# A change to a kernel

A Trainium2 kernel in Tile. Each change is traced through the code before it is run; then its result is given, and at the end why.

## The inputs

From the reference program:

~~~python
D_MODEL = 2048
BATCH = 1
SEQ = 256
DEPTH = 1
N_SUB = 3
D_FF = 5632
POOL_WINDOWS = (2, 4, 8, 16)
POOL_GROUPS = len(POOL_WINDOWS)
POOL_GROUP_W = D_MODEL // 8
POOL_W = POOL_GROUPS * POOL_GROUP_W
HEAD_DIM = 64
N_HEADS = 16
N_KV_HEADS = 2
GQA_GROUP = N_HEADS // N_KV_HEADS
WINDOW = 128
BLK = 128
NUM_BUCKETS = 32
MAX_EXACT = NUM_BUCKETS // 2
REL_MAX_DIST = 128
EPS = 1e-6
NEG_INF = -1e30
IN_SPLITS = (POOL_W, N_HEADS * HEAD_DIM, N_KV_HEADS * HEAD_DIM, N_KV_HEADS * HEAD_DIM, D_MODEL, D_MODEL)
IN_W = sum(IN_SPLITS)
kernel_name = "hybrid_pool_swa_gated_macaron_block"
_drawn_inputs = setup_inputs
def setup_inputs(seed: int = 0) -> dict:
    key = jax.random.key(seed)
    ks = jax.random.split(key, 24)
    L = DEPTH
    def dense(k, shape, fan_in):
        return jax.random.normal(k, shape, jnp.float32) * (fan_in ** -0.5)
    def gain(k, shape, s=0.05):
        return 1.0 + s * jax.random.normal(k, shape, jnp.float32)
    return {
        "x": jax.random.normal(ks[0], (BATCH, SEQ, D_MODEL), jnp.float32),
        "c": jax.random.normal(ks[1], (BATCH, D_MODEL), jnp.float32),
        "w_ada": dense(ks[2], (L, D_MODEL, 3 * N_SUB * D_MODEL), D_MODEL),
        "b_ada": 0.02 * jax.random.normal(ks[3], (L, 3 * N_SUB * D_MODEL), jnp.float32),
        "g_ffn1": gain(ks[4], (L, D_MODEL)),
        "w_ffn1_gu": dense(ks[5], (L, D_MODEL, 2 * D_FF), D_MODEL),
        "w_ffn1_down": dense(ks[6], (L, D_FF, D_MODEL), D_FF),
        "g_mix": gain(ks[7], (L, D_MODEL)),
        "w_in": dense(ks[8], (L, D_MODEL, IN_W), D_MODEL),
        "pool_mix": dense(ks[9], (L, POOL_GROUPS, POOL_GROUP_W, POOL_GROUP_W), POOL_GROUP_W),
        "pool_scale": gain(ks[10], (L, POOL_W), 0.1),
        "w_pool_up": dense(ks[11], (L, POOL_W, D_MODEL), POOL_W),
        "q_gain": gain(ks[12], (L, HEAD_DIM)),
        "k_gain": gain(ks[13], (L, HEAD_DIM)),
        "sinks": jax.random.normal(ks[14], (L, N_HEADS), jnp.float32),
        "rel_bias": 0.5 * jax.random.normal(ks[15], (NUM_BUCKETS, N_HEADS), jnp.float32),
        "w_attn_up": dense(ks[16], (L, N_HEADS * HEAD_DIM, D_MODEL), N_HEADS * HEAD_DIM),
        "w_o": dense(ks[17], (L, D_MODEL, D_MODEL), D_MODEL),
        "g_ffn2": gain(ks[18], (L, D_MODEL)),
        "w_ffn2_gu": dense(ks[19], (L, D_MODEL, 2 * D_FF), D_MODEL),
        "w_ffn2_down": dense(ks[20], (L, D_FF, D_MODEL), D_FF),
    }
def setup_inputs(seed=0):
    import zlib
    import numpy as np
    out = dict(_drawn_inputs(seed))
    spreads = {}
    factors = {'g_ffn1': 2.735,
     'g_mix': 3.112,
     'q_gain': 8.0,
     'k_gain': 8.0,
     'sinks': 21.376,
     'g_ffn2': 3.079}
    for name, (base, spread) in spreads.items():
        noise = np.random.default_rng([zlib.crc32(name.encode()), seed]).standard_normal(out[name].shape)
        drawn = base * np.exp(spread * noise) if base else spread * noise
        out[name] = __import__('jax').numpy.asarray(drawn.astype(out[name].dtype))
    for name, factor in factors.items():
        out[name] = (out[name] * factor).astype(out[name].dtype)
    return out
~~~

## The kernel

This version passes the check below.

~~~python
from contextlib import ExitStack
import concourse.bass as bass
import concourse.tile as tile
from concourse import mybir
from concourse._compat import with_exitstack
from concourse.masks import make_identity
F32 = mybir.dt.float32
F32R = mybir.dt.float32r
BF16 = mybir.dt.bfloat16
AF = mybir.ActivationFunctionType
ALU = mybir.AluOpType
AX = mybir.AxisListType
P = 128
D = 2048
S = 256
T = S // P
DFF = 5632
KD = D // P
KF = DFF // P
NH, NKV, HD = 16, 2, 64
POOL_WINDOWS = (2, 4, 8, 16)
PW = 1024
GW = 256
EPS = 1e-6
NEG = -1e30
CW = 512
SW = 1024
NB = 32
TOE = 384
RAW = 6
T2 = 3
TAIL = 4
NS = 6
@with_exitstack
def trunk_layer(ctx, tc, x, c, w_ada, b_ada, g_ffn1, w_ffn1_gu, w_ffn1_down, g_mix, w_in,
                pool_mix, pool_scale, w_pool_up, q_gain, k_gain, sinks, rel_bias, w_attn_up,
                w_o, g_ffn2, w_ffn2_gu, w_ffn2_down, pool_w, onehot, out):
    nc = tc.nc
    pool = lambda name, bufs=1, **kw: ctx.enter_context(tc.tile_pool(name=name, bufs=bufs, **kw))
    const = pool("const")
    sb = pool("sb")
    ps = pool("ps", space=bass.MemoryType.PSUM)
    dram = pool("dram", space=bass.MemoryType.DRAM)
    uid = [0]
    def nm(s):
        uid[0] += 1
        return f"{s}_{uid[0]}"
    def t_(shape, tag, bufs=1, dt=F32):
        return sb.tile(list(shape), dt, tag=tag, bufs=bufs, name=nm(tag))
    cur, rr = [0], [0]
    def bank_at(i, shape):
        return ps.tile(list(shape), F32, tag=f"bank{i}", name=nm("bank"))
    def bank(shape=(P, CW)):
        rr[0] = (rr[0] + 1) % 4
        return bank_at((1 - cur[0]) * 4 + rr[0], shape)
    ident = const.tile([P, P], F32, name="ident")
    make_identity(nc, ident)
    ones_f = const.tile([P, P], F32, name="ones_f")
    nc.gpsimd.memset(ones_f, 1.0)
    ones = const.tile([P, P], F32R, name="ones")
    nc.vector.tensor_copy(ones, ones_f)
    c_row = t_([KD, P], "t2", T2)
    nc.sync.dma_start(c_row, c[0].rearrange("(k p) -> k p", p=P))
    cb = bank((P, KD))
    nc.tensor.transpose(cb, c_row, ident[:KD, :KD])
    cs = const.tile([P, KD], F32, name="cs")
    nc.scalar.activation(cs, cb, AF.Silu)
    ada_v = w_ada[0].rearrange("(k p) n -> p k n", p=P)
    mcol = const.tile([P, 9, KD], F32, name="mcol")
    gates = {}
    def acc_sum(b, a):
        w = a.shape[1]
        hi = t_([P, w], "t2", T2, F32R)
        lo = t_([P, w], "t2", T2, F32R)
        nc.scalar.copy(hi, a)
        nc.vector.tensor_tensor(lo, a, hi.bitcast(F32), ALU.subtract)
        nc.tensor.matmul(b, ones, hi, start=True, stop=False)
        nc.tensor.matmul(b, ones, lo, start=False, stop=True)
    def mod_col(j, b, c0):
        k, n = c0 // P, b.shape[1] // P
        d = t_([P, n, P], "t2", T2)
        nc.vector.tensor_tensor(d, b.rearrange("p (a q) -> p a q", a=n),
                                ident.unsqueeze(1).to_broadcast([P, n, P]), ALU.mult)
        m = mcol[:, j, k:k + n]
        nc.vector.tensor_reduce(m, d, AX.X, ALU.add)
        i, o = j // 3, j % 3
        bc = bcol[:, (2 * i + o) * KD + k:(2 * i + o) * KD + k + n]
        if o == 0:
            nc.vector.tensor_tensor(m, m, bc, ALU.add)
        else:
            nc.vector.scalar_tensor_tensor(out=m, in0=m, scalar=1.0, in1=bc, op0=ALU.add, op1=ALU.add)
            nc.vector.tensor_tensor(m, m, gcol[:, i * KD + k:i * KD + k + n], ALU.mult)
    def ada_item(j, c0, i, a):
        if i == 0:
            a.append(t_([P, SW], "acc", 2))
            if j % 3 == 2:
                nc.gpsimd.memset(a[0], 0.0)
                nc.sync.dma_start(a[0][0:1, :], b_ada[0:1, j * D + c0:j * D + c0 + SW])
        raw = t_([P, 2, SW], "raw", RAW)
        nc.sync.dma_start(raw, ada_v[:, 2 * i:2 * i + 2, j * D + c0:j * D + c0 + SW])
        for k in range(2):
            sc = cs[:, 2 * i + k:2 * i + k + 1]
            if i == k == 0 and j % 3 != 2:
                nc.vector.tensor_scalar_mul(a[0], raw[:, k, :], sc)
            else:
                nc.vector.scalar_tensor_tensor(out=a[0], in0=raw[:, k, :], scalar=sc, in1=a[0],
                                               op0=ALU.mult, op1=ALU.add)
        if i < 7:
            return
        for o in range(0, SW, CW):
            b = bank()
            acc_sum(b, a[0][:, o:o + CW])
            if j % 3 == 2:
                if j not in gates:
                    gates[j] = t_([P, D], "gate", 1)
                nc.scalar.activation(gates[j][:, c0 + o:c0 + o + CW], b, AF.Copy, scale=1.0 if j == 5 else 0.5)
            else:
                mod_col(j, b, c0 + o)
    side, sidec = [], [0, 0]
    def ada_side(js, rate):
        sidec[:] = [0, rate]
        for j, c0 in js:
            a = []
            side.extend(lambda j=j, c0=c0, i=i, a=a: ada_item(j, c0, i, a) for i in range(8))
    def flush():
        while side:
            side.pop(0)()
    class Set:
        def __init__(self, w, nk, cols, stat, flip=True):
            self.w, self.nk, self.stat = w, nk, stat
            c0, cw = self.cols = cols
            self.chunks = [(o, min(CW, cw - o)) for o in range(0, cw, CW)]
            if flip:
                cur[0] = 1 - cur[0]
            self.banks = [[bank_at(cur[0] * 4 + 2 * t + i, (P, w)) for i, (_, w) in enumerate(self.chunks)]
                          for t in range(T)]
        def load(self, k0, n):
            c0, cw = self.cols
            raw = t_([P, n, cw], "raw", RAW)
            nc.sync.dma_start(raw, self.w[k0 * P:(k0 + n) * P, c0:c0 + cw].rearrange("(k p) n -> p k n", p=P))
            return raw
        def prep(self, k, raw_k, extra=False, fine=False):
            c0, cw = self.cols
            if extra:
                wx = t_([P, 2, cw], "sg", 1, F32R)
                wh, wl = wx[:, 0, :], wx[:, 1, :]
            else:
                wh = t_([P, cw], "wh", 3, F32R)
                wl = t_([P, cw], "wl", 3, F32R)
            nc.scalar.copy(wh, raw_k)
            step = CW if fine else cw
            for o in range(0, cw, step):
                e = slice(o, o + step)
                nc.vector.tensor_tensor(wl[:, e], raw_k[:, e], wh[:, e].bitcast(F32), ALU.subtract)
            return k, wh, wl, self.stat(k)
        def mm(self, item, t, chunks=None, k0=0, k1=None):
            k, wh, wl, (hi, lo) = item
            first, last = k == k0, k == (self.nk if k1 is None else k1) - 1
            sl = slice(t * P, (t + 1) * P)
            ch = [(i, slice(*self.chunks[i])) for i in range(len(self.chunks))]
            ch = [(i, slice(o.start, o.start + o.stop)) for i, o in ch if chunks is None or i in chunks]
            for i, o in ch:
                nc.tensor.matmul(self.banks[t][i], hi[:, sl], wh[:, o], start=first, stop=False)
            for i, o in ch:
                nc.tensor.matmul(self.banks[t][i], lo[:, sl], wh[:, o], start=False, stop=False)
            for i, o in ch:
                nc.tensor.matmul(self.banks[t][i], hi[:, sl], wl[:, o], start=False, stop=last)
        def step(self, k, raw_k, k0=0, k1=None):
            item = self.prep(k, raw_k)
            for t in range(T):
                self.mm(item, t, None, k0, k1)
    def run(s, hooks=None, k0=0, k1=None):
        grp = min(2 * SW // s.cols[1], 4)
        k1 = s.nk if k1 is None else k1
        for ka in range(k0, k1, grp):
            n = min(grp, k1 - ka)
            raw = s.load(ka, n)
            for k in range(n):
                s.step(ka + k, raw[:, k, :])
                if hooks and (ka + k) in hooks:
                    hooks[ka + k]()
            sidec[0] += sidec[1]
            while side and sidec[0] >= 1:
                sidec[0] -= 1
                side.pop(0)()
        return s.banks
    def pair_T(src, f0, dst_fn):
        b = bank()
        for f in range(2):
            for t in range(T):
                nc.tensor.transpose(b[:, (2 * f + t) * P:(2 * f + t + 1) * P], src(t, f0 + f), ident)
        dst_fn(f0, b)
    ssq = const.tile([P, T, 5], F32, name="ssq")
    nc.gpsimd.memset(ssq, 2 * EPS)
    st = const.tile([P, 8, T], F32, name="st")
    def sumsq(t, n):
        junk = t_([P, CW], "junk", 1, BF16)
        nc.scalar.activation(junk, x_sb[:, t, n * CW:(n + 1) * CW], AF.Square, scale=(D / 2) ** -0.5,
                             accum_out=ssq[:, t, n:n + 1])
    def rsqrt2(v2, s0, r0, a):
        nc.scalar.activation(s0, v2, AF.Sqrt, scale=0.5)
        nc.vector.reciprocal(r0, s0)
        if v2.shape[1] == 1:
            nc.vector.scalar_tensor_tensor(out=a, in0=v2, scalar=r0, in1=r0, op0=ALU.mult, op1=ALU.mult)
        else:
            nc.vector.tensor_tensor(a, r0, r0, ALU.mult)
            nc.vector.tensor_tensor(a, a, v2, ALU.mult)
        nc.vector.tensor_scalar(a, a, -0.25, 1.5, ALU.mult, ALU.add)
    def rstd(t):
        v2, s0, r0, a = (st[:, i, t:t + 1] for i in range(4))
        nc.vector.tensor_reduce(v2, ssq[:, t, :], AX.X, ALU.add)
        rsqrt2(v2, s0, r0, a)
    def scaled(n, t):
        xn = t_([P, CW], "t2", T2)
        nc.vector.tensor_scalar(xn, x_sb[:, t, n * CW:(n + 1) * CW], st[:, 2, t:t + 1], st[:, 3, t:t + 1],
                                ALU.mult, ALU.mult)
        return xn
    def h_T(xn):
        b = bank()
        for f in range(4):
            nc.tensor.transpose(b[:, f * P:(f + 1) * P], xn[:, f * P:(f + 1) * P], ident)
        return b
    def h_mod(b, n, t, jb, hh, hl, fine=False, fs=range(4)):
        h = t_([P, 4, P], "t2", T2)
        ks = [(f, 4 * n + f) for f in fs]
        d = lambda k, w: (slice(None), slice(k, k + w), slice(t * P, (t + 1) * P))
        for f, k in ks:
            g_, b_, src = mcol[:, jb + 1, k:k + 1], mcol[:, jb, k:k + 1], b[:, f * P:(f + 1) * P]
            if fine and t == 0 and f % 2 == 0:
                nc.vector.tensor_scalar(h[:, f, :], src, g_, b_, ALU.mult, ALU.add)
            else:
                nc.scalar.activation(h[:, f, :], src, AF.Identity, scale=g_, bias=b_)
            if fine:
                nc.scalar.copy(hh[d(k, 1)], h[:, f:f + 1, :])
                nc.vector.tensor_tensor(hl[d(k, 1)], h[:, f:f + 1, :], hh[d(k, 1)].bitcast(F32), ALU.subtract)
        if not fine:
            e = d(4 * n, 4)
            nc.scalar.copy(hh[e], h)
            nc.vector.tensor_tensor(hl[e], h, hh[e].bitcast(F32), ALU.subtract)
    def h_tok(n, t, jb, hh, hl):
        h_mod(h_T(scaled(n, t)), n, t, jb, hh, hl)
    def new_h():
        return t_([P, KD, S], "hh", 1, F32R), t_([P, KD, S], "hl", 1, F32R)
    def split_stat(src, kept=None):
        cache = {}
        def halves(hi, lo, k, n):
            nc.scalar.copy(hi, src[:, k:k + n, :])
            nc.vector.tensor_tensor(lo, src[:, k:k + n, :], hi.bitcast(F32), ALU.subtract)
            return hi, lo
        def stat(k):
            ka = k - k % 2
            c = cache if kept is None or not 4 <= k < 4 + KD else kept[2]
            if ka not in c:
                n = min(2, src.shape[1] - ka)
                if c is cache:
                    hl_ = [t_([P, 2, S], tag, 2, F32R)[:, :n, :] for tag in ("sh", "sl")]
                else:
                    hl_ = [a[:, ka - 4:ka - 2, :] for a in kept[:2]]
                c[ka] = halves(*hl_, ka, n)
            hi, lo = c[ka]
            return hi[:, k - ka, :], lo[:, k - ka, :]
        return stat
    def residual(banks, c0, jgate, after, toks=range(T), chunks=range(2)):
        for t in toks:
            for i in chunks:
                cs_ = slice(c0 + i * CW, c0 + (i + 1) * CW)
                y = t_([P, CW], "t2", T2)
                nc.vector.tensor_tensor(y, banks[t][i], gates[jgate][:, cs_], ALU.mult)
                nc.vector.tensor_tensor(x_sb[:, t, cs_], x_sb[:, t, cs_], y, ALU.add)
                after(t, (c0 + i * CW) // CW)
    def sqrt_table():
        nc.scalar.activation(st[:, 6, 0:1], ssq[:, 1, 1:2], AF.Sqrt)
    def tail(s, c0, jgate, after):
        items = []
        for ka in range(s.nk - TAIL, s.nk, 2):
            raw = s.load(ka, 2)
            for k in range(2):
                items.append(s.prep(ka + k, raw[:, k, :], extra=len(items) == TAIL - 1, fine=True))
        for i in range(2):
            for it in items:
                s.mm(it, 0, (i,))
        residual(s.banks, c0, jgate, after, (0,))
        yield
        for i in range(2):
            for it in items:
                s.mm(it, 1, (i,))
        residual(s.banks, c0, jgate, after, (1,), (0,))
        yield
        residual(s.banks, c0, jgate, after, (1,), (1,))
    def transition(s, c0, jgate, jb, nxt):
        tl = tail(s, c0, jgate, sumsq)
        next(tl)
        rstd(0)
        xn = scaled(0, 0)
        next(tl)
        hh, hl = new_h()
        h_mod(h_T(xn), 0, 0, jb, hh, hl, True)
        n = nxt(lambda k: (hh[:, k, :], hl[:, k, :]))
        items = []
        for ka in range(0, TAIL, 2):
            raw = n.load(ka, 2)
            for k in range(2):
                items.append(n.prep(ka + k, raw[:, k, :], extra=len(items) == TAIL - 1, fine=True))
            if ka == 0:
                next(tl, None)
                rstd(1)
                xn = scaled(0, 1)
        for it in items:
            n.mm(it, 0)
        h_mod(h_T(xn), 0, 1, jb, hh, hl, True)
        for t in range(T):
            h_tok(1, t, jb, hh, hl)
        for it in items:
            n.mm(it, 1)
        ht = lambda m: (lambda: [h_tok(m, t, jb, hh, hl) for t in range(T)])
        run(n, {4: ht(2), 8: ht(3)}, TAIL)
        return n.banks, hh, hl
    def store_T(src, f0, n, actT):
        def dst(f, b):
            k = f0 // P + f
            nc.scalar.copy(actT[:, k:k + 2, :].rearrange("p a b -> p (a b)"), b)
        return [lambda f=f: pair_T(lambda t, f: src[:, t, f * P:(f + 1) * P], f, dst) for f in range(0, n // P, 2)]
    def silu_to(sg, g):
        for t in range(T):
            for i in range(len(g[0])):
                nc.scalar.activation(sg[:, t, i * CW:(i + 1) * CW], g[t][i], AF.Silu)
    def times(sg, u):
        for t in range(T):
            for i in range(len(u[0])):
                a = sg[:, t, i * CW:(i + 1) * CW]
                nc.vector.tensor_tensor(a, u[t][i], a, ALU.mult)
    def hook(fs):
        return {3: lambda: [f() for f in fs]} if fs else None
    def ffn(w_gu, w_down, hh, hl, actT, f0, pend, sg, g, jgate, after):
        stat = lambda k: (hh[:, k, :], hl[:, k, :])
        while f0 < DFF:
            fw = min(SW, DFF - f0)
            if sg is None:
                if g is None:
                    g = run(Set(w_gu, KD, (f0, fw), stat), hook(pend))
                    pend = []
                sg = t_([P, T, fw], "sg", 1)
                silu_to(sg, g)
                g = None
            times(sg, run(Set(w_gu, KD, (DFF + f0, fw), stat), hook(pend)))
            pend = store_T(sg, f0, fw, actT)
            sg = None
            f0 += fw
        kept = (*new_h(), {})
        s = Set(w_down, KF, (0, SW), split_stat(actT, kept))
        b = run(s, hook(pend))
        residual(b, 0, jgate, after)
        if jgate == 2:
            sqrt_table()
        s = Set(w_down, KF, (SW, SW), split_stat(actT, kept))
        run(s, None, 0, KF - TAIL)
        flush()
        return s
    x_sb = const.tile([P, T, D], F32, name="x_sb")
    def ada_block(c0, w, shared):
        acc, banks = [], []
        nk = SW // w
        def f(k0):
            raw = t_([P, nk, 2, w], "raw", RAW)
            for j in (1, 0):
                nc.sync.dma_start(raw[:, :, j, :], ada_v[:, k0:k0 + nk, j * D + c0:j * D + c0 + w])
            if k0 == 0:
                banks.extend(bank((P, w)) for _ in range(2))
                acc.append(t_([P, 2, w], "acc", 2))
            for kk in range(k0, k0 + nk):
                sc, r = cs[:, kk:kk + 1], raw[:, kk - k0]
                if shared and kk % 2 == 0:
                    for j in range(2):
                        nc.tensor.matmul(banks[j], sc.to_broadcast([P, P]), r[:, j, :], start=kk == 0, stop=False)
                elif kk == (1 if shared else 0):
                    nc.vector.tensor_scalar_mul(acc[0], r, sc)
                else:
                    nc.vector.scalar_tensor_tensor(out=acc[0], in0=r, scalar=sc, in1=acc[0],
                                                   op0=ALU.mult, op1=ALU.add)
            if k0 + nk == KD:
                for j in (1, 0):
                    nc.tensor.matmul(banks[j], ones_f, acc[0][:, j, :], start=not shared, stop=True)
                    mod_col(j, banks[j], c0)
        return [lambda k0=k0: f(k0) for k0 in range(0, KD, nk)]
    nc.sync.dma_start(x_sb, x[0].rearrange("(t p) d -> p t d", p=P))
    KG, KB = 3 * KD + PW // P, 6 * KD
    gcol = const.tile([P, KG], F32, name="gcol")
    bcol = const.tile([P, KB], F32, name="bcol")
    grow = t_([KG, P], "t2", T2)
    for i, g in enumerate((g_ffn1, g_mix, g_ffn2, pool_scale)):
        n = g.shape[1] // P
        nc.sync.dma_start(grow[i * KD:i * KD + n, :], g[0].rearrange("(k p) -> k p", p=P))
    brow = t_([KB, P], "t2", T2)
    for i in range(3):
        nc.sync.dma_start(brow[2 * KD * i:2 * KD * (i + 1), :],
                          b_ada[0, 3 * i * D:(3 * i + 2) * D].rearrange("(k p) -> k p", p=P))
    for col, row in ((gcol, grow), (bcol, brow)):
        n = row.shape[0]
        b = bank((P, n))
        nc.tensor.transpose(b, row, ident[:n, :n])
        nc.vector.tensor_copy(col, b)
    psc = gcol[:, 3 * KD:]
    for t in range(T):
        for n in range(4):
            sumsq(t, n)
        rstd(t)
    for f in ada_block(0, 256, True):
        f()
    hh, hl = new_h()
    hstat = lambda k: (hh[:, k, :], hl[:, k, :])
    actT = t_([P, KF, S], "big", 1)
    part = [actT[:, a:a + 8, :].rearrange("p a b -> p (a b)").rearrange("p (t n) -> p t n", t=T)
            for a in (20, 28, 36, 12, None, 4)[:NS] if a]
    part.insert(4, t_([P, T, SW], "sg", 1))
    cols = [(i // 2 * SW + i % 2 * DFF, SW) for i in range(NS)]
    xT = [h_T(scaled(0, t)) for t in range(T)]
    for t in range(T):
        h_mod(xT[t], 0, t, 0, hh, hl, True, (0, 1))
    for n in range(4):
        nxt = ada_block((n + 1) * CW, CW, False) if n < 3 else []
        for i in range(NS):
            s = Set(w_ffn1_gu[0], KD, cols[i], hstat)
            for q in range(2):
                k0 = 4 * n + 2 * q
                if n == i == 0 and q == 1:
                    for f in ada_block(256, 256, True):
                        f()
                    for t in range(T):
                        h_mod(xT[t], 0, t, 0, hh, hl, True, (2, 3))
                raw = s.load(k0, 2)
                for k in range(2):
                    s.step(k0 + k, raw[:, k, :], 4 * n, 4 * n + 4)
                if n < 3 and 2 * i + q == (9 if n == 0 else 8):
                    for t in range(T):
                        h_tok(n + 1, t, 0, hh, hl)
                if nxt and 2 * i + q >= (1 if n == 0 else 0):
                    nxt.pop(0)()
            for t in range(T):
                for c_ in range(2):
                    a = part[i][:, t, c_ * CW:(c_ + 1) * CW]
                    b = s.banks[t][c_]
                    if n == 0:
                        nc.scalar.copy(a, b)
                    else:
                        nc.vector.tensor_tensor(a, b, a, ALU.add)
                    if n == 3 and i % 2 == 0:
                        nc.scalar.activation(a, a, AF.Silu)
                    if n == 3 and i % 2 == 1:
                        g = part[i - 1][:, t, c_ * CW:(c_ + 1) * CW]
                        nc.vector.tensor_tensor(g, a, g, ALU.mult)
    pend = sum((store_T(part[2 * i], i * SW, SW, actT) for i in range(NS // 2)), [])
    ada_side([(j, c) for j in (2, 4, 3) for c in (0, SW)] + [(7, 0)], 0.82)
    s = ffn(w_ffn1_gu[0], w_ffn1_down[0], hh, hl, actT, NS // 2 * SW, pend, part[4] if NS == 5 else None, None, 2, sumsq)
    WI = w_in[0]
    QO, KO, UO, GA, GB = PW, PW + NH * HD, 0, PW + NH * HD + 2 * NKV * HD, PW + NH * HD + 2 * NKV * HD + D
    rel = const.tile([NB + 1, NH], F32, name="rel")
    nc.gpsimd.memset(rel[NB:NB + 1, :], NEG)
    nc.sync.dma_start(rel[0:NB, :], rel_bias)
    oh = t_([NB + 1, TOE], "t2", T2)
    nc.sync.dma_start(oh, onehot)
    toe = dram.tile([NH, TOE], F32, name="toe")
    def toeplitz():
        bt = bank((P, TOE))
        nc.tensor.matmul(bt[:NH, :], rel, oh, start=True, stop=True)
        rt = t_([NH, TOE], "t2", T2)
        nc.vector.tensor_copy(rt, bt[:NH, :])
        nc.sync.dma_start(toe, rt)
    toeplitz()
    sink = const.tile([P, NH], F32, name="sink")
    nc.sync.dma_start(sink, sinks[0:1, :].to_broadcast([P, NH]))
    gq = const.tile([P, 2], F32, name="gq")
    for hf in range(2):
        nc.sync.dma_start(gq[hf * HD:(hf + 1) * HD, 0:1], q_gain[0].rearrange("(p o) -> p o", o=1))
        nc.sync.dma_start(gq[hf * HD:(hf + 1) * HD, 1:2], k_gain[0].rearrange("(p o) -> p o", o=1))
    nc.vector.tensor_scalar_mul(gq[:, 0:1], gq[:, 0:1], HD ** -0.5)
    flip = const.tile([P, P], F32, name="flip")
    nc.gpsimd.memset(flip, 0.0)
    nc.gpsimd.affine_select(out=flip, in_=flip, compare_op=ALU.not_equal, fill=1.0, base=-(P - 1),
                            pattern=[[1, P]], channel_multiplier=1)
    def carve(o, *shape):
        n = 1
        for s_ in shape:
            n *= s_
        assert o + n <= KF * S
        a = big[:, o:o + n]
        if len(shape) == 2:
            return a.rearrange("p (a b) -> p a b", b=shape[1])
        return a.rearrange("p (a b c) -> p a b c", b=shape[1], c=shape[2])
    def evac(banks, dst):
        for t in range(T):
            for i, b in enumerate(banks[t]):
                w = b.shape[1]
                nc.scalar.copy(dst[:, t, i * CW:i * CW + w], b)
    b, hh, hl = transition(s, SW, 2, 3, lambda stat: Set(WI, KD, (QO, PW), stat, flip=False))
    big = t_([P, KF * S], "big", 1)
    q_sb = carve(0, T, PW)
    mixT = carve(0, 8, S)
    attnT = carve(2048, 8, S)
    u_sb = carve(4096, T, PW)
    kv_sb = carve(6144, T, 256)
    qT = carve(6656, 8, S)
    kT = carve(8704, NKV, S)
    vR = carve(9216, T, P)
    lg = carve(9472, 4, TOE)
    poolw = carve(9472, 4, TOE)
    sa_ = carve(4096, T, SW)
    mT = carve(6144, KD, S)
    nc.sync.dma_start(poolw, pool_w.rearrange("g p n -> p g n"))
    ada_side([(j, c) for j in (5, 6) for c in (0, SW)] + [(7, SW)], 0.56)
    evac(b, q_sb)
    evac(run(Set(WI, KD, (KO, 256), hstat)), kv_sb)
    NQK = NH + NKV
    qs = const.tile([P, 6, T, NQK], F32, name="qs")
    def qk_norm():
        for t in range(T):
            for o, src, h0, nh in ((0, q_sb, 0, 8), (CW, q_sb, 8, 8), (0, kv_sb, NH, NKV)):
                w = nh * HD
                sq = t_([P, w], "t2", T2)
                nc.vector.tensor_tensor(sq, src[:, t, o:o + w], src[:, t, o:o + w], ALU.mult)
                nc.vector.tensor_reduce(qs[:, 0, t, h0:h0 + nh], sq.rearrange("p (h d) -> p h d", d=HD), AX.X, ALU.add)
        nc.vector.tensor_scalar(qs[:, 1], qs[:, 0], 2.0 / HD, 2 * EPS, ALU.mult, ALU.add)
        rsqrt2(qs[:, 1], qs[:, 2], qs[:, 3], qs[:, 4])
        nc.vector.tensor_tensor(qs[:, 5], qs[:, 3], qs[:, 4], ALU.mult)
        for t in range(T):
            q3 = q_sb[:, t, :].rearrange("p (h d) -> p h d", d=HD)
            nc.vector.tensor_tensor(q3, q3, qs[:, 5, t, 0:NH].unsqueeze(2).to_broadcast([P, NH, HD]), ALU.mult)
            k3 = kv_sb[:, t, 0:P].rearrange("p (h d) -> p h d", d=HD)
            nc.vector.tensor_tensor(k3, k3, qs[:, 5, t, NH:NQK].unsqueeze(2).to_broadcast([P, NKV, HD]), ALU.mult)
        for a in range(0, 8, 2):
            def dst(f0, b):
                nc.scalar.activation(qT[:, f0:f0 + 2, :].rearrange("p a b -> p (a b)"), b, AF.Copy, scale=gq[:, 0:1])
            pair_T(lambda t, f: q_sb[:, t, f * P:(f + 1) * P], a, dst)
        b = bank()
        for kv in range(NKV):
            for t in range(T):
                o = kv * S + (T - 1 - t) * P
                kd = t_([P, 2, HD], "t2", T2)
                for r in range(2):
                    nc.vector.tensor_copy(kd[:, r, :], kv_sb[:, t, kv * HD:(kv + 1) * HD])
                nc.tensor.matmul(b[:, o:o + P], kd.rearrange("p a b -> p (a b)"), flip, start=True, stop=True)
        nc.scalar.activation(kT.rearrange("p a b -> p (a b)"), b, AF.Copy, scale=gq[:, 1:2])
        b = bank((P, S))
        for t in range(T):
            nc.tensor.matmul(b[:, t * P:(t + 1) * P], flip, kv_sb[:, t, P:2 * P], start=True, stop=True)
        nc.scalar.copy(vR.rearrange("p a b -> p (a b)"), b)
    HB = 4
    am = const.tile([P, 8, 2, HB], F32, name="am")
    def heads(h0):
        l, kv = lg, h0 // 8
        bias = [t_([P, 2, S], "sh", 2) for _ in range(2)]
        for i in range(2):
            nc.sync.dma_start(bias[i], bass.AP(tensor=toe[:].tensor, offset=toe[:].offset + (h0 + 2 * i) * TOE,
                                               ap=[[1, P], [TOE, 2], [1, S]]))
        for i in range(HB):
            h = h0 + i
            r = slice((h % 2) * HD, (h % 2 + 1) * HD)
            b = bank((P, TOE))
            nc.tensor.matmul(b[:, 0:S], qT[r, h // 2, P:2 * P], kT[r, kv, :], start=True, stop=True)
            nc.tensor.matmul(b[:, S:TOE], qT[r, h // 2, 0:P], kT[r, kv, P:2 * P], start=True, stop=True)
            nc.vector.tensor_tensor(l[:, i, 0:S], b[:, 0:S], bias[i // 2][:, i % 2, :], ALU.add)
            nc.vector.tensor_tensor(l[:, i, S:TOE], b[:, S:TOE], bias[i // 2][:, i % 2, 0:P], ALU.add)
        m, ng, sm, es, rc, dn = (am[:, i] for i in range(6))
        for blk, (a, e) in enumerate(((0, S), (S, TOE))):
            nc.vector.tensor_reduce(m[:, blk, :], l[:, :, a:e], AX.X, ALU.max)
            nc.vector.tensor_tensor(m[:, blk, :], m[:, blk, :], sink[:, h0:h0 + HB], ALU.max)
            nc.vector.tensor_tensor(es[:, blk, :], sink[:, h0:h0 + HB], m[:, blk, :], ALU.subtract)
        nc.vector.tensor_scalar_mul(ng, m, -1.0)
        nc.scalar.activation(es, es, AF.Exp)
        for i in range(HB):
            for blk, (a, e) in enumerate(((0, S), (S, TOE))):
                nc.scalar.activation(l[:, i, a:e], l[:, i, a:e], AF.Exp, bias=ng[:, blk, i:i + 1],
                                     accum_out=sm[:, blk, i:i + 1])
        nc.vector.tensor_tensor(dn, sm, es, ALU.add)
        nc.vector.reciprocal(rc, dn)
        for i in range(HB):
            for blk, (a, e) in enumerate(((0, S), (S, TOE))):
                nc.vector.tensor_scalar_mul(l[:, i, a:e], l[:, i, a:e], rc[:, blk, i:i + 1])
    def heads_out(h0):
        l, kv = lg, h0 // 8
        pT = t_([P, 3, HB, P], "sg", 1)
        for i in range(HB):
            b = bank((P, TOE))
            for g in range(3):
                nc.tensor.transpose(b[:, g * P:(g + 1) * P], l[:, i, g * P:(g + 1) * P], ident)
            nc.scalar.copy(pT[:, :, i, :], b.rearrange("p (g q) -> p g q", g=3))
        b1 = bank((P, 2, P))
        b0 = bank((P, 2, P))
        for hf in range(2):
            r = slice(hf * HD, (hf + 1) * HD)
            vs = slice(kv * HD, (kv + 1) * HD)
            nc.tensor.matmul(b1[r], vR[:, 1, vs], pT[:, 0, hf::2, :], start=True, stop=False)
            nc.tensor.matmul(b1[r], vR[:, 0, vs], pT[:, 1, hf::2, :], start=False, stop=True)
            nc.tensor.matmul(b0[r], vR[:, 0, vs], pT[:, 2, hf::2, :], start=True, stop=True)
        a = h0 // 2
        nc.vector.tensor_copy(attnT[:, a:a + 2, P:2 * P], b1)
        nc.vector.tensor_copy(attnT[:, a:a + 2, 0:P], b0)
    def pooling():
        pT_ = t_([P, 8, S], "sg", 1)
        for a in range(0, 8, 2):
            b = bank((P, 2, S))
            g = a // 2
            for f in range(2):
                lhs = lambda t: u_sb[:, t, (a + f) * P:(a + f + 1) * P]
                nc.tensor.matmul(b[:, f, :], lhs(0), poolw[:, g, 0:S], start=True, stop=False)
                nc.tensor.matmul(b[:, f, P:S], lhs(1), poolw[:, g, S:TOE], start=False, stop=True)
            nc.vector.tensor_copy(pT_[:, a:a + 2, :], b)
        pm = t_([P, 8, GW], "raw", RAW)
        nc.sync.dma_start(pm, pool_mix[0].rearrange("g (k p) d -> p (g k) d", p=P))
        for g in range(4):
            for dd in range(2):
                b = bank((P, S))
                for k in range(2):
                    nc.tensor.matmul(b, pm[:, 2 * g + k, dd * P:(dd + 1) * P], pT_[:, 2 * g + k, :],
                                     start=k == 0, stop=k == 1)
                a = 2 * g + dd
                nc.scalar.activation(mixT[:, a, :], b, AF.Copy, scale=psc[:, a:a + 1])
    evac(run(Set(WI, KD, (UO, PW), hstat), {6: qk_norm}), u_sb)
    def sig(banks, s):
        for t in range(T):
            for i in range(2):
                nc.scalar.activation(s[:, t, i * CW:(i + 1) * CW], banks[t][i], AF.Sigmoid)
        return s
    H = lambda f, h0: (lambda: f(h0))
    hk = {1: pooling, 3: H(heads, 0), 9: lambda: (heads_out(0), heads(4)), 15: H(heads_out, 4)}
    hk2 = {1: H(heads, 8), 7: lambda: (heads_out(8), heads(12)), 13: H(heads_out, 12)}
    for half_ in range(2):
        c0 = half_ * SW
        sa = sig(run(Set(WI, KD, (GA + c0, SW), hstat), hk), sa_)
        yp = run(Set(w_pool_up[0], 8, (c0, SW), split_stat(mixT)))
        for t in range(T):
            for i in range(2):
                a = sa[:, t, i * CW:(i + 1) * CW]
                nc.vector.tensor_tensor(a, yp[t][i], a, ALU.mult)
        sgb = sig(run(Set(WI, KD, (GB + c0, SW), hstat), hk2 if half_ == 0 else None), t_([P, T, SW], "sg", 1))
        ya = run(Set(w_attn_up[0], 8, (c0, SW), split_stat(attnT)))
        for t in range(T):
            for i in range(2):
                a = sgb[:, t, i * CW:(i + 1) * CW]
                nc.vector.tensor_tensor(a, ya[t][i], a, ALU.mult)
                nc.vector.tensor_tensor(a, a, sa[:, t, i * CW:(i + 1) * CW], ALU.add)
        def tr(sgb=sgb, half_=half_):
            def dst(f, b):
                k = half_ * 8 + f
                nc.scalar.copy(mT[:, k:k + 2, :].rearrange("p a b -> p (a b)"), b)
            for f in range(0, 8, 2):
                pair_T(lambda t, f: sgb[:, t, f * P:(f + 1) * P], f, dst)
        hk = {3: tr}
    residual(run(Set(w_o[0], KD, (0, SW), split_stat(mT)), hk), 0, 5, sumsq)
    sqrt_table()
    s = Set(w_o[0], KD, (SW, SW), split_stat(mT))
    run(s, None, 0, KD - TAIL)
    flush()
    ov = out[0].rearrange("(t p) d -> p t d", p=P)
    def store(t, n):
        nc.sync.dma_start(ov[:, t, n * CW:(n + 1) * CW], x_sb[:, t, n * CW:(n + 1) * CW])
    g, hh, hl = transition(s, SW, 5, 6, lambda stat: Set(w_ffn2_gu[0], KD, (0, SW), stat, flip=False))
    ada_side([(8, 0), (8, SW)], 0.15)
    actT = t_([P, KF, S], "big", 1)
    s = ffn(w_ffn2_gu[0], w_ffn2_down[0], hh, hl, actT, 0, [], None, g, 8, store)
    for _ in tail(s, SW, 8, store):
        pass
_INS = ['x', 'c', 'w_ada', 'b_ada', 'g_ffn1', 'w_ffn1_gu', 'w_ffn1_down', 'g_mix', 'w_in', 'pool_mix',
        'pool_scale', 'w_pool_up', 'q_gain', 'k_gain', 'sinks', 'rel_bias', 'w_attn_up', 'w_o',
        'g_ffn2', 'w_ffn2_gu', 'w_ffn2_down']
_OUTS = [((1, S, D), 'float32')]
def _shape_constants():
    import numpy as np
    pw = np.zeros((4, P, TOE), np.float32)
    for g, w in enumerate(POOL_WINDOWS):
        full = np.zeros((S, S), np.float64)
        for t in range(S):
            lo = max(t + 1 - w, 0)
            full[lo:t + 1, t] = 1.0 / min(t + 1, w)
            full[t, t] -= 1.0
        pw[g, :, 0:S] = full[0:P]
        pw[g, :, S:] = full[P:, P:]
    n = np.arange(TOE) - (P - 1)
    nf = np.maximum(n, 1).astype(np.float32)
    ex = NB // 2
    large = ex + (np.log(nf / ex) / np.log(128 / ex) * (NB - ex)).astype(np.int32)
    bucket = np.where(n < ex, n, np.minimum(large, NB - 1))
    oh = np.zeros((NB + 1, TOE), np.float32)
    for a in range(TOE):
        oh[bucket[a] if 0 <= n[a] < 128 else NB, a] = 1.0
    return pw, oh
def kernel(**inputs):
    import numpy as _np
    import concourse.bacc as _bacc
    import concourse.tile as _tile
    from concourse import mybir as _mybir
    from concourse.bass_utils import run_bass_kernel_spmd as _run
    nc = _bacc.Bacc("TRN2", target_bir_lowering=False, num_devices=1)
    arrays, args = {}, []
    for name in _INS:
        a = _np.ascontiguousarray(inputs[name])
        arrays[f"in_{name}_dram"] = a
        args.append(nc.dram_tensor(f"in_{name}_dram", a.shape, _mybir.dt.from_np(a.dtype), kind="ExternalInput").ap())
    for name, a in zip(("pool_w", "onehot"), _shape_constants()):
        arrays[f"const_{name}_dram"] = a
        args.append(nc.dram_tensor(f"const_{name}_dram", a.shape, _mybir.dt.from_np(a.dtype), kind="ExternalInput").ap())
    for i, (shape, dtype) in enumerate(_OUTS):
        dt = _mybir.dt.from_np(_np.dtype(dtype))
        args.append(nc.dram_tensor(f"out_{i}_dram", shape, dt, kind="ExternalOutput").ap())
    with _tile.TileContext(nc) as tc:
        trunk_layer(tc, *args)
    r = _run(nc, [arrays], core_ids=[0])
    return r.results[0]["out_0_dram"]
~~~

## The check

Each version is built for the chip and then run in the instruction-level simulator with its race detector on. The run must end, and the outputs must be finite and agree with the reference within bounds. A version can fail by a data race, a semaphore race, a deadlock, NaN or inf, wrong values, a read of memory that it has not written, or a refusal by the build. The simulator fills memory that was never written with NaN and refuses most reads of bytes that still belong to an earlier tile. Tile gives a tile its slot at its first write; tiles of one tag take their slots in the order in which the code first writes them, while other ready work may be reordered; a deadlock over slots is found when the kernel is built.

## Change 1, to the kernel above

~~~diff
--- before.py
+++ after.py
@@ -30,7 +30,7 @@
 RAW = 6
 T2 = 3
 TAIL = 4
-NS = 6
+NS = 7
 @with_exitstack
 def trunk_layer(ctx, tc, x, c, w_ada, b_ada, g_ffn1, w_ffn1_gu, w_ffn1_down, g_mix, w_in,
                 pool_mix, pool_scale, w_pool_up, q_gain, k_gain, sinks, rel_bias, w_attn_up,
@@ -59,12 +59,12 @@
     nc.gpsimd.memset(ones_f, 1.0)
     ones = const.tile([P, P], F32R, name="ones")
     nc.vector.tensor_copy(ones, ones_f)
-    c_row = t_([KD, P], "t2", T2)
-    nc.sync.dma_start(c_row, c[0].rearrange("(k p) -> k p", p=P))
-    cb = bank((P, KD))
-    nc.tensor.transpose(cb, c_row, ident[:KD, :KD])
+    x_sb = const.tile([P, T, D], F32, name="x_sb")
+    KG, KB = 3 * KD + PW // P, 6 * KD
+    gcol = const.tile([P, KG], F32, name="gcol")
+    bcol = const.tile([P, KB], F32, name="bcol")
+    psc = gcol[:, 3 * KD:]
     cs = const.tile([P, KD], F32, name="cs")
-    nc.scalar.activation(cs, cb, AF.Silu)
     ada_v = w_ada[0].rearrange("(k p) n -> p k n", p=P)
     mcol = const.tile([P, 9, KD], F32, name="mcol")
     gates = {}
@@ -356,101 +356,207 @@
         run(s, None, 0, KF - TAIL)
         flush()
         return s
-    x_sb = const.tile([P, T, D], F32, name="x_sb")
-    def ada_block(c0, w, shared):
-        acc, banks = [], []
-        nk = SW // w
-        def f(k0):
-            raw = t_([P, nk, 2, w], "raw", RAW)
-            for j in (1, 0):
-                nc.sync.dma_start(raw[:, :, j, :], ada_v[:, k0:k0 + nk, j * D + c0:j * D + c0 + w])
-            if k0 == 0:
-                banks.extend(bank((P, w)) for _ in range(2))
-                acc.append(t_([P, 2, w], "acc", 2))
-            for kk in range(k0, k0 + nk):
-                sc, r = cs[:, kk:kk + 1], raw[:, kk - k0]
-                if shared and kk % 2 == 0:
-                    for j in range(2):
-                        nc.tensor.matmul(banks[j], sc.to_broadcast([P, P]), r[:, j, :], start=kk == 0, stop=False)
-                elif kk == (1 if shared else 0):
-                    nc.vector.tensor_scalar_mul(acc[0], r, sc)
-                else:
-                    nc.vector.scalar_tensor_tensor(out=acc[0], in0=r, scalar=sc, in1=acc[0],
-                                                   op0=ALU.mult, op1=ALU.add)
-            if k0 + nk == KD:
-                for j in (1, 0):
-                    nc.tensor.matmul(banks[j], ones_f, acc[0][:, j, :], start=not shared, stop=True)
-                    mod_col(j, banks[j], c0)
-        return [lambda k0=k0: f(k0) for k0 in range(0, KD, nk)]
-    nc.sync.dma_start(x_sb, x[0].rearrange("(t p) d -> p t d", p=P))
-    KG, KB = 3 * KD + PW // P, 6 * KD
-    gcol = const.tile([P, KG], F32, name="gcol")
-    bcol = const.tile([P, KB], F32, name="bcol")
+    order = tc.manual_schedule()
+    order.__enter__()
+    c_row = t_([KD, P], "t2", T2)
+    nc.sync.dma_start(c_row, c[0].rearrange("(k p) -> k p", p=P))
+    for t in range(T):
+        nc.sync.dma_start(x_sb[:, t, :], x[0, t * P:(t + 1) * P, :])
     grow = t_([KG, P], "t2", T2)
     for i, g in enumerate((g_ffn1, g_mix, g_ffn2, pool_scale)):
         n = g.shape[1] // P
-        nc.sync.dma_start(grow[i * KD:i * KD + n, :], g[0].rearrange("(k p) -> k p", p=P))
+        nc.gpsimd.dma_start(grow[i * KD:i * KD + n, :], g[0].rearrange("(k p) -> k p", p=P))
     brow = t_([KB, P], "t2", T2)
     for i in range(3):
-        nc.sync.dma_start(brow[2 * KD * i:2 * KD * (i + 1), :],
-                          b_ada[0, 3 * i * D:(3 * i + 2) * D].rearrange("(k p) -> k p", p=P))
-    for col, row in ((gcol, grow), (bcol, brow)):
-        n = row.shape[0]
-        b = bank((P, n))
-        nc.tensor.transpose(b, row, ident[:n, :n])
-        nc.vector.tensor_copy(col, b)
-    psc = gcol[:, 3 * KD:]
-    for t in range(T):
-        for n in range(4):
-            sumsq(t, n)
-        rstd(t)
-    for f in ada_block(0, 256, True):
-        f()
+        nc.gpsimd.dma_start(brow[2 * KD * i:2 * KD * (i + 1), :],
+                            b_ada[0, 3 * i * D:(3 * i + 2) * D].rearrange("(k p) -> k p", p=P))
+    def ada_load(c0, w, k0):
+        nk = SW // w
+        raw = t_([P, nk, 2, w], "raw", RAW)
+        for j in (1, 0):
+            nc.sync.dma_start(raw[:, :, j, :], ada_v[:, k0:k0 + nk, j * D + c0:j * D + c0 + w])
+        return raw
+    def ada_acc(acc, r, kk, first):
+        sc = cs[:, kk:kk + 1]
+        if first:
+            nc.vector.tensor_scalar_mul(acc, r, sc)
+        else:
+            nc.vector.scalar_tensor_tensor(out=acc, in0=r, scalar=sc, in1=acc, op0=ALU.mult, op1=ALU.add)
+    def ada_col(k, n, j, sums):
+        m = mcol[:, j, k:k + n]
+        if j == 0:
+            nc.vector.tensor_tensor(m, sums, bcol[:, k:k + n], ALU.add)
+        else:
+            nc.vector.scalar_tensor_tensor(out=m, in0=sums, scalar=1.0, in1=bcol[:, KD + k:KD + k + n],
+                                           op0=ALU.add, op1=ALU.add)
+            nc.vector.tensor_tensor(m, m, gcol[:, k:k + n], ALU.mult)
+    def x_T(k, b):
+        xn = t_([P, T, 2 * P], "t2", T2)
+        for t in range(T):
+            nc.scalar.activation(xn[:, t, :], x_sb[:, t, k * P:(k + 2) * P], AF.Copy, scale=st[:, 4, t:t + 1])
+        for f in range(2):
+            for t in range(T):
+                nc.tensor.transpose(b[:, f, t * P:(t + 1) * P], xn[:, t, f * P:(f + 1) * P], ident)
+        return b
+    def h_pair(b, k):
+        h = t_([P, 2, S], "t2", T2)
+        for f in range(2):
+            nc.scalar.activation(h[:, f, :], b[:, f, :], AF.Identity, scale=mcol[:, 1, k + f:k + f + 1],
+                                 bias=mcol[:, 0, k + f:k + f + 1])
+        nc.scalar.copy(hh[:, k:k + 2, :], h)
+        nc.vector.tensor_tensor(hl[:, k:k + 2, :], h, hh[:, k:k + 2, :].bitcast(F32), ALU.subtract)
+    actT = t_([P, KF, S], "big", 1)
+    region = lambda a: actT[:, a:a + 8, :].rearrange("p a b -> p (a b)").rearrange("p (t n) -> p t n", t=T)
+    part = [region(a) for a in (0, 24, 8, 32, 16)] + [t_([P, T, SW], "gate", 1), t_([P, T, SW], "sg", 1)]
+    cols = [(i // 2 * SW + (0 if i % 2 or i == NS - 1 else DFF), SW) for i in range(NS)]
+    xT_sb = actT[:, 40:44, :]
     hh, hl = new_h()
     hstat = lambda k: (hh[:, k, :], hl[:, k, :])
-    actT = t_([P, KF, S], "big", 1)
-    part = [actT[:, a:a + 8, :].rearrange("p a b -> p (a b)").rearrange("p (t n) -> p t n", t=T)
-            for a in (20, 28, 36, 12, None, 4)[:NS] if a]
-    part.insert(4, t_([P, T, SW], "sg", 1))
-    cols = [(i // 2 * SW + i % 2 * DFF, SW) for i in range(NS)]
-    xT = [h_T(scaled(0, t)) for t in range(T)]
-    for t in range(T):
-        h_mod(xT[t], 0, t, 0, hh, hl, True, (0, 1))
-    for n in range(4):
-        nxt = ada_block((n + 1) * CW, CW, False) if n < 3 else []
-        for i in range(NS):
-            s = Set(w_ffn1_gu[0], KD, cols[i], hstat)
-            for q in range(2):
-                k0 = 4 * n + 2 * q
-                if n == i == 0 and q == 1:
-                    for f in ada_block(256, 256, True):
-                        f()
-                    for t in range(T):
-                        h_mod(xT[t], 0, t, 0, hh, hl, True, (2, 3))
-                raw = s.load(k0, 2)
-                for k in range(2):
-                    s.step(k0 + k, raw[:, k, :], 4 * n, 4 * n + 4)
-                if n < 3 and 2 * i + q == (9 if n == 0 else 8):
-                    for t in range(T):
-                        h_tok(n + 1, t, 0, hh, hl)
-                if nxt and 2 * i + q >= (1 if n == 0 else 0):
-                    nxt.pop(0)()
-            for t in range(T):
-                for c_ in range(2):
-                    a = part[i][:, t, c_ * CW:(c_ + 1) * CW]
-                    b = s.banks[t][c_]
-                    if n == 0:
-                        nc.scalar.copy(a, b)
+    segs = [(i, 0, 2) for i in range(6)] + [(6, 0, 6)] + [(i, 2, 6) for i in (5, 4, 3, 2, 1)] + [(0, 2, 10)]
+    segs += [(i, 6, 10) for i in range(1, 6)] + [(6, 6, KD)] + [(i, 10, KD) for i in (5, 4, 3, 2, 1, 0)]
+    pairs = [(n, ka) for n, (i, k0, k1) in enumerate(segs) for ka in range(k0, k1, 2)]
+    sets, raws, items = {}, {}, {}
+    def load(p, split=False):
+        n, ka = pairs[p]
+        if n not in sets:
+            sets[n] = Set(w_ffn1_gu[0], KD, cols[segs[n][0]], hstat)
+        c0, cw = sets[n].cols
+        raws[p] = raw = t_([P, 2, cw], "raw", RAW)
+        src = w_ffn1_gu[0][ka * P:(ka + 2) * P, c0:c0 + cw].rearrange("(k p) n -> p k n", p=P)
+        for k in range(2) if split else [slice(0, 2)]:
+            nc.sync.dma_start(raw[:, k], src[:, k])
+    def prep(p, k):
+        n, ka = pairs[p]
+        items[p, k] = sets[n].prep(ka + k, raws[p][:, k, :])
+    def mm(p, k):
+        n, ka = pairs[p]
+        for t in range(T):
+            sets[n].mm(items[p, k], t, None, segs[n][1], segs[n][2])
+    def evac(p):
+        n, ka = pairs[p]
+        i, k0, k1 = segs[n]
+        if ka + 2 < k1:
+            return
+        for t in range(T):
+            for c_ in range(2):
+                e = slice(c_ * CW, (c_ + 1) * CW)
+                a, b = part[i][:, t, e], sets[n].banks[t][c_]
+                if k0 == 0:
+                    nc.scalar.copy(a, b)
+                else:
+                    nc.vector.tensor_tensor(a, b, a, ALU.add)
+                if k1 == KD:
+                    if i % 2 or i == NS - 1:
+                        nc.scalar.activation(a, a, AF.Silu)
                     else:
-                        nc.vector.tensor_tensor(a, b, a, ALU.add)
-                    if n == 3 and i % 2 == 0:
-                        nc.scalar.activation(a, a, AF.Silu)
-                    if n == 3 and i % 2 == 1:
-                        g = part[i - 1][:, t, c_ * CW:(c_ + 1) * CW]
+                        g = part[i + 1][:, t, e]
                         nc.vector.tensor_tensor(g, a, g, ALU.mult)
-    pend = sum((store_T(part[2 * i], i * SW, SW, actT) for i in range(NS // 2)), [])
+    braw = [ada_load(0, 2 * P, k0) for k0 in (0, 4, 8, 12)]
+    load(0, True)
+    cb = bank_at(4, (P, KD))
+    nc.tensor.transpose(cb, c_row, ident[:KD, :KD])
+    nc.scalar.activation(cs, cb, AF.Silu)
+    bsum = [[bank_at(2 * j + a, (P, 1)) for a in range(2)] for j in range(2)]
+    acc0 = t_([P, 2, 2 * P], "acc", 2)
+    def first_pe(kk, j):
+        for a in range(2):
+            nc.tensor.matmul(bsum[j][a], braw[kk // 4][:, kk % 4, j, a * P:(a + 1) * P], cs[:, kk:kk + 1],
+                             start=kk == 0, stop=False)
+    for k0 in range(0, KD, 4):
+        r = braw[k0 // 4]
+        if k0 < 12:
+            for kk in (k0, k0 + 2):
+                for j in (1, 0):
+                    first_pe(kk, j)
+                ada_acc(acc0, r[:, kk - k0 + 1], kk + 1, kk == 0)
+        else:
+            for j in (1, 0):
+                for kk in (k0, k0 + 2):
+                    ada_acc(acc0[:, j], r[:, kk - k0 + 1, j], kk + 1, False)
+                    first_pe(kk, j)
+                for a in range(2):
+                    nc.tensor.matmul(bsum[j][a], acc0[:, j, a * P:(a + 1) * P], ones_f[:, 0:1], start=False, stop=True)
+                for a in range(2):
+                    ada_col(a, 1, j, bsum[j][a])
+        if k0 < 8:
+            t = k0 // 4
+            for n in range(4):
+                sumsq(t, n)
+            rstd(t)
+            nc.vector.tensor_tensor(st[:, 4, t:t + 1], st[:, 2, t:t + 1], st[:, 3, t:t + 1], ALU.mult)
+        if k0 == 4:
+            for col, row in ((gcol, grow), (bcol, brow)):
+                n = row.shape[0]
+                b = bank_at(4, (P, n))
+                nc.tensor.transpose(b, row, ident[:n, :n])
+                nc.vector.tensor_copy(col, b)
+        if k0 == 8:
+            b0 = x_T(0, bank_at(5, (P, 2, S)))
+            for k in (2, 4):
+                b = x_T(k, bank_at(4 + k // 4 * 2 + 2 if k == 2 else 7, (P, 2, S)))
+                nc.scalar.copy(xT_sb[:, k - 2:k, :], b)
+            load(1)
+            prep(0, 0)
+            prep(0, 1)
+    h = t_([P, 2, S], "t2", T2)
+    for f in range(2):
+        nc.scalar.activation(h[:, f, :], b0[:, f, :], AF.Identity, scale=mcol[:, 1, f:f + 1], bias=mcol[:, 0, f:f + 1])
+        nc.scalar.copy(hh[:, f, :], h[:, f, :])
+        nc.vector.tensor_tensor(hl[:, f, :], h[:, f, :], hh[:, f, :].bitcast(F32), ALU.subtract)
+    blocks = [(2, 2, (0, 1, 2, 3), 5), (4, 2, (4, 5, 6, 6), 7), (6, 4, (8, 9, 10, 11, 12, 13, 15, 16), 18),
+              (10, 4, (17, 19, 20, 21, 22, 24, 25, 26), 28), (14, 2, (28, 30, 31, 32), 35)]
+    pieces, ends, accs, araw = {}, {}, {}, {}
+    for k, n, at, e in blocks:
+        for i, s_ in enumerate(at):
+            pieces.setdefault(s_, []).append((k, n, i))
+        ends[e] = (k, n)
+    def piece_load(k, n, i):
+        araw[k, i] = ada_load(k * P, n * P, i * (SW // (n * P)))
+    def piece(k, n, i):
+        if i == 0:
+            accs[k] = t_([P, 2, n * P], "acc", 2)
+        nk = SW // (n * P)
+        for kk in range(nk):
+            ada_acc(accs[k], araw[k, i][:, kk], i * nk + kk, i + kk == 0)
+    def block_end(k, n):
+        b = bank((P, 2, n))
+        for j in (1, 0):
+            for a in range(n):
+                nc.tensor.matmul(b[:, j, a:a + 1], accs[k][:, j, a * P:(a + 1) * P], ones_f[:, 0:1],
+                                 start=True, stop=True)
+            ada_col(k, n, j, b[:, j, :])
+        for q in range(k, k + n, 2):
+            h_pair(xT_sb[:, q - 2:q, :] if q < 6 else x_T(q, bank((P, 2, S))), q)
+    def turn(p):
+        return store_T(part[2 * p + 1], p * SW, SW, actT)
+    small = {}
+    for s_, fs in ((45, turn(2)), (51, turn(1))):
+        for i, f in enumerate(fs):
+            small.setdefault(s_ + i, []).append(f)
+    for q in pieces.get(0, ()):
+        piece_load(*q)
+    for p in range(len(pairs)):
+        if p + 2 < len(pairs):
+            load(p + 2)
+        for q in pieces.get(p + 1, ()):
+            piece_load(*q)
+        if p + 1 < len(pairs):
+            prep(p + 1, 0)
+        mm(p, 0)
+        if p in ends:
+            block_end(*ends[p])
+        for f in small.get(p, ()):
+            f()
+        if p + 1 < len(pairs):
+            prep(p + 1, 1)
+        mm(p, 1)
+        for q in pieces.get(p, ()):
+            piece(*q)
+        evac(p)
+    pend = turn(0)
+    order.__exit__(None, None, None)
     ada_side([(j, c) for j in (2, 4, 3) for c in (0, SW)] + [(7, 0)], 0.82)
-    s = ffn(w_ffn1_gu[0], w_ffn1_down[0], hh, hl, actT, NS // 2 * SW, pend, part[4] if NS == 5 else None, None, 2, sumsq)
+    s = ffn(w_ffn1_gu[0], w_ffn1_down[0], hh, hl, actT, NS // 2 * SW, pend, part[NS - 1], None, 2, sumsq)
     WI = w_in[0]
     QO, KO, UO, GA, GB = PW, PW + NH * HD, 0, PW + NH * HD + 2 * NKV * HD, PW + NH * HD + 2 * NKV * HD + D
     rel = const.tile([NB + 1, NH], F32, name="rel")
~~~

### Trace

1. Hunks in order.
- `NS = 6` becomes 7. It sizes `cols` and `segs`, and `ffn` still starts at `NS // 2 * SW` = 3072.
- The early hunk drops the `c_row`/`cb` load and moves `x_sb`, `gcol`, `bcol` and `psc` (const pool) up.
- The large hunk removes `ada_block` and the old four-phase loop. It adds `tc.manual_schedule()`, gpsimd DMAs for `grow`/`brow`, `ada_load` (tag `raw`), `ada_acc`, `ada_col`, `x_T` and `h_pair` (tag `t2`).
- It also adds `part` over actT regions plus one `gate` and one `sg` tile, `xT_sb` in actT 40..43, and a 56-pair pipeline over the tags `bank0`..`bank7`, `raw`, `wh`, `wl` and `acc`.
- The `ffn` call now gets `part[NS - 1]` as `sg`.

2. Pair numbering, by hand. Segments 0..5 are `(i, 0, 2)`, giving p=0..5 with ka=0. Segment 6 is `(6, 0, 6)`, giving p=6,7,8 with ka=0,2,4. Segments 7..11 take two pairs each, p=9..18. Segment 12 is `(0, 2, 10)`, p=19..22. Segments 13..17 take p=23..32, segment 18 takes p=33..37, and segments 19..24 take three each, p=38..55.

3. Are the `h` columns ready in program order? `ends` is {5:(2,2), 7:(4,2), 18:(6,4), 28:(10,4), 35:(14,2)}. First reads: ka=2 at p=7, ka=4 at p=8, ka=6 at p=21, ka=10 at p=35, ka=14 at p=37. Each write is placed earlier in the code, so on text order alone this holds.

4. First modulation columns. `first_pe` uses a 128-column slice of `braw` as stationary and `cs[:, kk:kk + 1]` as moving, so the output is [128, 1] with features on partitions. Even kk go there and odd kk into `acc0`, which the `ones_f[:, 0:1]` matmul folds in with `start=False`. The four `bsum` tiles sit in banks 0..3, one group per bank, so no `first_mm` clears another group's bits, which is the zero-region hazard the Trainium skill's PSUM page describes. `ada_col` has one PSUM input and matches `mod_col`'s offsets (k, KD+k, gcol k). Sound.

5. Tag `t2`, three slots. `c_row`, `grow` and `brow` are all read by k0=4, and the first `xn` is written at k0=8. Every later tile is consumed soon after its write. Each is 2 KiB per partition, as before.

6. Tag `raw`, six slots. Four `braw` plus `load(0)` plus `load(1)` fill all six; the seventh, `piece_load(2,2,0)`, follows the last use of `braw[0]`. The fullest trip is p=5: raws 6 and 7, araw for step 5, and two for step 6, so five live. It fits.

7. Tags `wh`/`wl`, three slots. Two are held before the loop and `prep(1,0)` takes the third. `prep(1,1)` comes after `mm(0,0)`, which frees the first. At p=1, `prep(2,0)` follows `mm(0,1)`. For `acc`, at most two live: accs[2] with accs[4] at p=4, and accs[6] with accs[10] at p=17.

8. Do actT regions collide? Parts 0..4 cover 0-7, 24-31, 8-15, 32-39 and 16-23; `xT_sb` is 40-43. `turn(2)` writes 16-23 from p=45, after part 4 is folded into part 5 at p=43. `turn(1)` writes 8-15 from p=51, after p=49. `turn(0)` writes 0-7 inside `ffn`, after p=55. Odd i takes Silu before its even partner multiplies it, and the columns agree. No collision.

9. Which half does each Set use? `cur` starts at 0 and each creation flips it. `sets[0]` gets `cur`=1, banks 4..7; `sets[1]` gets banks 0..3. So even n uses 4..7 and odd n uses 0..3. Creation happens in `load`, two pairs ahead of the matmuls. The banks used before the loop (cb, gcol, bcol in 4; b0 in 5; 6 and 7 for the other `x_T`) are read before `mm(0,0)` first writes those slots, and slots go at first write. That part closes.

10. Which half does `bank()` give inside the loop? It returns `(1 - cur[0]) * 4 + rr[0]`, the half opposite the latest created Set. With a lookahead of two, the latest Set may be the next one, and the half opposite it belongs to the Set still accumulating.

Trip p=5: `sets[6]` was created at p=4 by `load(6)`, so `cur`=1 and `bank((P, 2, n))` lands in 0..3; no earlier call moved `rr`, so it is `bank1`. The current `sets[5]` is odd and owns 0..3. `mm(5, 0)` has written all four, while `mm(5, 1)` and `evac(5)` come after `block_end(2, 2)`. In written order, the PE meets the block's matmul, which needs `bank1`, before the `mm(5, 1)` that lets `bank1` go.

11. Could reordering rescue this? At p=5 perhaps: `mm(5,1)` needs nothing from `block_end`, so a free scheduler could run it and the evacuation first. How `manual_schedule` treats order is not in the printed lines. Trip p=7 must therefore be checked without assuming order.

12. Trip p=7. `load(9)` opens segment 7, creating `sets[7]`: the eighth flip, `cur`=0. `block_end(4, 2)` calls `bank()` and gets one of 4..7. `sets[6]` is even and owns 4,5,6,7 (two tokens by two chunks), written since `mm(6, 0)` with `start`. It stays open until `evac(8)`, since `evac` returns early while `ka + 2 < k1`.

`mm(8, 0)` has k=4 and reads `hh[:, 4, :]` through `hstat`. The only writer of those bytes is `h_pair(xT_sb[:, 2:4, :], 4)` in `block_end(4, 2)`, whose scale and bias come from `ada_col` reading the new bank tile.

The cycle: the bank tile waits for the release of the `sets[6]` tile; that waits for `mm(8)` and `evac(8)`; `mm(8)` waits for `hh[4:6]`; that waits for the bank tile. The tags have one slot (`pool("ps")`, bufs=1), so no other slot exists. No reordering breaks it.

13. Is it isolated? At p=18, `cur`=1 from `sets[12]` while `sets[11]` holds 0..3; p=28 and p=45 are alike. At p=35 `sets[18]` is both latest and current, so the halves differ there.

14. Forecast. Data flow, arithmetic, regions and the SBUF tags hold. The lookahead creation of Sets makes `bank()` point into the accumulating half. At p=5 this blocks in program order, and at p=7 it is a true dependence cycle on any order. The slot deadlock should be found at build, ahead of any numerical result. The remaining doubt is the unseen behaviour of `manual_schedule`.

Verdict before the run: it deadlocks (chance of passing: 6 in 100).

### Result

The version deadlocked.

~~~text
DeadlockException: Deadlock detected!
Tile bank_108_537 (needed by I-538, InstMatmult from kernel.py::525) is waiting for a slot of tag 'bank1' of pool 'ps' (bufs=1); all of that tag's slots are held by bank_83_415.
Tile raw_121_620 (needed by I-621, InstDMACopy from kernel.py::427) is waiting for a slot of tag 'raw' of pool 'sb' (bufs=6); all of that tag's slots are held by raw_103_513, raw_104_515, raw_105_518, raw_112_574, raw_96_467, raw_97_469.
Tile big_1192_6487 (needed by I-6488, InstDMACopy from kernel.py::614) is waiting for a slot of tag 'big' of pool 'sb' (bufs=1); all of that tag's slots are held by big_4_98.
If the tiles on a line above must be live at the same time, raise bufs= for their tag or give some of them another tag.
  line 810, in kernel: with _tile.TileContext(nc) as tc:
~~~

## Trying a fix

Step 10 found it: bank_108_537, wanted by I-538 on `bank1`, is the p=5 block tile, and its holder bank_83_415 belongs to `sets[5]`. The `raw` and `big` lines likely follow. `bank()` needs the half opposite the pair being multiplied, including at step 13's trips.

~~~diff
--- before.py
+++ after.py
@@ -420,4 +420,5 @@
         n, ka = pairs[p]
         if n not in sets:
+            cur[0] = n % 2
             sets[n] = Set(w_ffn1_gu[0], KD, cols[segs[n][0]], hstat)
         c0, cw = sets[n].cols
@@ -544,4 +545,5 @@
             prep(p + 1, 0)
         mm(p, 0)
+        cur[0] = 1 - pairs[p][0] % 2
         if p in ends:
             block_end(*ends[p])
~~~

Each Set keeps its banks by segment parity, while `block_end` and the turns draw from the other half, whose previous Set is already evacuated and whose next is not yet written. The loop ends with `cur` at 1, as before, so `ffn` alternates correctly. No SBUF space is added; `raw` peaks at six before the loop. A numerical or scheduling fault hidden by the deadlock remains possible, but the counts make passing likely. Chance of passing: 86 in 100.

The patched version passed the check.

The patched version passed the check, not run on a chip; the deadlock is gone and the order runs through to `pend = turn(0)`. The patch cures the fault: Sets are still created two pairs ahead, and no part of the change is given up. The two assignments to `cur[0]` ran together, so neither is proven alone. The other `bank()` calls of that loop, in `small`, sit below the second assignment and are covered.

## Why change 1 failed

While a 1024-wide Set accumulates, `bank()` gives a tile outside its banks only if `cur[0]` names its half. Before the change each Set in the first feed-forward loop was created directly before its own load and matmuls, so the latest Set was the current one. Creating Sets in `load(p + 2)` broke that. The rule comes from the one-slot bank tags; the printed lines do not define `manual_schedule`.

On a chip. The build stops while the instructions are being ordered, so no program exists and nothing reaches a chip.

The trace in hindsight. The forecast was right. Step 1 errs in a detail on which the run does not turn: `NS` sizes `cols`, but `segs` is written out in literal numbers and does not use it. Step 10 decided it, with p=5, `bank1` and the holder in `sets[5]`. Step 11's doubt, "Could reordering rescue this?", is settled: the build did not move `mm(5, 1)` and `evac(5)` ahead. The p=7 cycle of step 12 recounts correctly (the second `bank()` call gives `bank6`, which `sets[6]` holds, and `mm(8, 0)` needs `hh` column 4), but the first run stopped at p=5 and did not show it. The patched version has neither fault.

To carry over. When a change prefetches loads by creating objects that also toggle a double-buffer selector, check at each helper allocation whether the selector still names the buffer half now accumulating, or already the next one.
